# A change to a kernel

A Trainium2 kernel in Tile. Each change is traced through the code before it is run; then its result is given, and at the end why.

## The inputs

From the reference program:

~~~python
D_MODEL = 1024
BATCH = 1
SEQ = 512
DEPTH = 1
GRID_W = 64
CTX_LEN = 256
MIX_WIDTH = D_MODEL
RWKV_WIDTH = MIX_WIDTH // 2
HEAD_SIZE = 64
RWKV_HEADS = RWKV_WIDTH // HEAD_SIZE
FNET_WIDTH = MIX_WIDTH - RWKV_WIDTH
FNET_GROUPS = 8
FNET_GROUP_W = FNET_WIDTH // FNET_GROUPS
DECAY_LORA = 64
ICLR_LORA = 64
GATE_LORA = 128
N_DIR = 2
SHIFT_WIDTH = 3 * RWKV_WIDTH + N_DIR * (DECAY_LORA + ICLR_LORA + GATE_LORA)
IN_WIDTH = SHIFT_WIDTH + FNET_WIDTH
N_EXPERTS = 32
TOP_K = 4
D_FF = D_MODEL
SWIGLU_LIMIT = 7.0
SWIGLU_ALPHA = 1.702
EXPERT_BLOCK = 128
DEEPNORM_ALPHA = (2.0 * DEPTH) ** 0.25
DEEPNORM_BETA = (8.0 * DEPTH) ** -0.25
LN_EPS = 1e-5
GN_EPS = 64e-5
DEPTH_2 = 2
HEAD_DIM = 64
Q_BLOCK = 128
ROPE_THETA = 10000.0
EPS = 1e-6
NSA_HEADS = 8
NSA_KV_GROUPS = 2
NSA_CMP_LEN = 32
NSA_CMP_STRIDE = 16
NSA_CMP_HIDDEN = 128
NSA_SEL_LEN = 64
NSA_SEL_TOPK = 16
NSA_WINDOW = 512
FORCE_SCORE = 1e9
NSA_WIDTH = NSA_HEADS * HEAD_DIM
NSA_KV_WIDTH = NSA_KV_GROUPS * HEAD_DIM
def setup_inputs(seed=0):
    out = dict(first_inputs(seed))
    for name, value in second_inputs(seed + 1).items():
        if name != "x":
            out[name + "_2"] = value
    return out
def setup_inputs(seed=0):
    import zlib
    import numpy as np
    out = dict(_drawn_inputs(seed))
    spreads = {}
    factors = {'c_ctx': 2.88,
     'b_ada': 3.591,
     'w2_decay': 8.0,
     'a0': 3.39,
     'a2_iclr': 3.948,
     'r_k': 7.457,
     'k_k': 5.135,
     'k_a': 5.708,
     'gn_g': 8.0,
     'gn_b': 8.0,
     'b_fno': 8.0,
     'b_router': 8.0,
     'b1': 8.0,
     'b2': 8.0,
     'norm_g_2': 3.075,
     'mem_norm_g_2': 8.0,
     'nsa_q_norm_2': 8.0,
     'nsa_k_norm_2': 8.0,
     'cmp_pe_k_2': 8.0,
     'cmp_pe_v_2': 4.24,
     'fox_q_norm_2': 8.0,
     'fox_k_norm_2': 8.0,
     'mem_q_norm_2': 8.0,
     'mem_k_norm_2': 8.0}
    for name, (base, spread) in spreads.items():
        noise = np.random.default_rng([zlib.crc32(name.encode()), seed]).standard_normal(out[name].shape)
        drawn = base * np.exp(spread * noise) if base else spread * noise
        out[name] = __import__('jax').numpy.asarray(drawn.astype(out[name].dtype))
    for name, factor in factors.items():
        out[name] = (out[name] * factor).astype(out[name].dtype)
    return out
~~~

## The kernel

This version passes the check below. Parts that the changes do not touch are left out, as marked.

~~~python
from contextlib import ExitStack
import numpy as np
import concourse.bass as bass
import concourse.tile as tile
from concourse import mybir
from concourse.masks import make_identity
F = mybir.dt.float32
R = mybir.dt.float32r
I32 = mybir.dt.int32
AF = mybir.ActivationFunctionType
OP = mybir.AluOpType
AX = mybir.AxisListType
# ... lines 13 to 40 left out
def rowbc(ap, n, parts=128):
    return bass.AP(tensor=ap.tensor, offset=ap.offset, ap=[[0, parts], [1, n]])
def rsqrt(nc, x, y, h, t):
    nc.vector.tensor_scalar(y.bitcast(I32), x.bitcast(I32), 1, None, op0=OP.arith_shift_right)
# ... lines 45 to 56 left out
    at = [(round(x[0], 6), j, i, x[1]) if isinstance(x, tuple) else (0, j, i, x) for j, l in enumerate(lists) for i, x in enumerate(l)]
# ... lines 58 to 64 left out
def ahead(loads, parts):
    def step(j):
        def f():
            if j == 0:
                loads[0]()
            if j + 1 < len(loads):
                loads[j + 1]()
            parts[j]()
        return f
    return [step(j) for j in range(len(parts))]
class Blk1:
    def __init__(self, tc, ins, ctx, ident, ones, ps, dram):
        self.tc, self.nc, self.i, self.ps, self.dram = tc, tc.nc, ins, ps, dram
        self.ident, self.ones, self.ctx = ident, ones, ctx
        self.c = ctx.enter_context(tc.tile_pool(name="f1c", bufs=1, side="right"))
# ... lines 80 to 85 left out
        nc, I, c = self.nc, self.i, self.c
# ... lines 87 to 124 left out
    def mod_in(self, tmp):
        nc, I = self.nc, self.i
# ... lines 127 to 129 left out
        sg = tmp.tile([16, 128], F, name="csg")
        nc.scalar.activation(sg, cr, AF.Tanh, scale=0.5)
        nc.vector.tensor_scalar(sg, sg, 0.5, 0.5, op0=OP.mult, op1=OP.add)
        nc.vector.tensor_tensor(cr, cr, sg, op=OP.mult)
        p = self.psum()
        nc.tensor.transpose(p[:, :16], cr, self.ident[:16, :16])
        self.cc = self.c.tile([128, 8, 2], F, name="ccol")
        nc.vector.tensor_copy(self.cc, p[:, :16].rearrange("p (a k) -> p k a", a=2))
    def mod_first(self, wr, pool):
        nc, I, c = self.nc, self.i, self.c
# ... lines 140 to 168 left out
    def mod_rest(self, pool):
        nc, I = self.nc, self.i
        wa = I["w_ada"][0]
        self.modD = self.dram.tile([6, 1024], F, name="modR")
        acc, raw = {}, {}
        def load(q):
            def f():
                h, k = q // 8, q % 8
                w = raw[q] = pool.tile([128, 1024], F, name="mraw", tag="mraw", bufs=2)
                nc.sync.dma_start(w, wa[k * 128:(k + 1) * 128, 2048 + h * 1024:3072 + h * 1024])
            return f
# ... lines 180 to 200 left out
        def fold():
# ... lines 202 to 205 left out
            g1, b1, sh, sc, G, B = (t[:, j] for j in range(6))
# ... lines 207 to 211 left out
        return ahead([load(q) for q in range(32)], [add(q) for q in range(32)])
    def memory(self, pool):
        nc, I = self.nc, self.i
        M = {}
        self.memD = self.dram.tile([128, 8, 256], F, name="memD")
        def load():
            M["x"] = pool.tile([128, 2, 1024], F, name="memx")
            nc.sync.dma_start(M["x"], I["mem_2"][0].rearrange("(t p) n -> p t n", p=128))
            M["T"] = pool.tile([128, 8, 256], F, name="memT")
# ... lines 221 to 250 left out
    def front(self):
        tc, nc, I, c = self.tc, self.nc, self.i, self.c
        self.x0 = self.dram.tile([512, 1024], F, name="x0D")
        with tc.tile_pool(name="fh", bufs=1) as hp, tc.tile_pool(name="ft", bufs=1) as tmp, tc.tile_pool(name="fw", bufs=2) as wp:
# ... lines 255 to 258 left out
            with tc.tile_pool(name="fx", bufs=1) as xp, tc.tile_pool(name="fwa", bufs=4) as wr:
# ... lines 260 to 265 left out
                for t in range(6):
                    src = I["x"][0][t * 128:(t + 1) * 128, :] if t < 4 else I["ctx"][0][(t - 4) * 128:(t - 3) * 128, :]
# ... lines 268 to 337 left out
            def later(dst, src):
                todo.append(lambda: nc.sync.dma_start(dst, src))
            def group(c0, n, ctx, evac):
                def load(j):
                    def f():
                        cs = slice(c0 + j * 128, c0 + j * 128 + 128)
                        raw = raws[c0, j] = wp.tile([128, 8, 128], F, name="wraw")
                        nc.sync.dma_start(raw, w[:, cs].rearrange("(k p) n -> p k n", p=128))
                    return f
                def part(j):
                    def f():
                        raw = raws[c0, j]
                        hi = wp.tile([128, 8, 128], R, name="whi")
# ... lines 351 to 421 left out
            parts = ahead(sum([g[0] for g in gs], []), sum([g[1] for g in gs], []))
# ... lines 423 to 438 left out
        ss = pool.tile([128, 4, 768], F, name="kn")
# ... lines 440 to 451 left out
    def open_wkv(self):
        tc, nc, I = self.tc, self.nc, self.i
# ... lines 454 to 457 left out
        wc = self.wA = self.ctx.enter_context(tc.tile_pool(name="wA", bufs=1, side="right", reuse_waits="tile"))
# ... lines 459 to 469 left out
    def wkv(self):
        tc, nc = self.tc, self.nc
        get = self.get
        self.xa.append(self.keep(tc.tile_pool(name="xa1", bufs=1, reuse_waits="tile")))
        with tc.tile_pool(name="wB", bufs=1, reuse_waits="tile") as wc, tc.tile_pool(name="wx", bufs=2, reuse_waits="tile") as wx:
# ... lines 475 to 497 left out
        return self.wB.tile(shape, F, name=name, tag="t", bufs=self.nt[1])
# ... lines 499 to 501 left out
    def unit(self, u):
# ... lines 503 to 505 left out
        def load():
            for nm, src, on in (("k", self.kD, True), ("kn", self.knD, True), ("r", self.rD, lat)):
                if on:
                    S[nm] = self.tt(nm)
                    nc.sync.dma_start(S[nm].rearrange("p h n t -> p (h n t)"), src[:, u - (6 - src.shape[1])].rearrange("p h d t -> p (h d t)"))
        def lora(i):
            def f():
                w, src, nm = ((self.w2[0], self.lw, "sw"), (self.w2[1], self.la, "a"))[i]
# ... lines 514 to 549 left out
            nc.gpsimd.tensor_tensor(a, a, S["kn"], op=OP.mult)
# ... lines 551 to 555 left out
        def keys3():
            ar = S["ar"] = self.ubuf(u, [128, 4, 2, 4, 2, 64], "ar")
            kn = S["kn"]
# ... lines 559 to 754 left out
    def late_loads(self):
        nc, I = self.nc, self.i
# ... lines 757 to 769 left out
        def two():
# ... lines 771 to 773 left out
    def fourier(self):
        nc, X = self.nc, self.X
        def first():
# ... lines 777 to 823 left out
        nc, I, X = self.nc, self.i, self.X
# ... lines 825 to 835 left out
    def gn(self, u, room, small, done):
# ... lines 837 to 844 left out
        def load(d):
            def f():
                Z["y", d], Z["q", d], Z["v", d], Z["p", d] = room(d)
                nc.sync.dma_start(Z["y", d], self.yD[d][r0:r0 + 128, :])
                nc.sync.dma_start(Z["v", d], self.vtD[d][r0:r0 + 128, :])
                nc.sync.dma_start(Z["p", d].rearrange("p (h t) -> p h t", t=128), self.prD[:, u - 2, :, d, :])
                if d == 0:
                    Z["s"] = small.tile([128, 2, 8], F, name="gns", tag="gns", bufs=2)
            return f
# ... lines 854 to 913 left out
    def gn_end(self, pool, oh, ol, spare):
        nc, I, X = self.nc, self.i, self.X
# ... lines 916 to 926 left out
        loads, body = self.gn(5, room, pool, keep)
# ... lines 928 to 933 left out
        def fetch():
            for f in loads:
                f()
            for u in (3, 4, 2):
                for d in range(2):
                    get(d, u)
# ... lines 940 to 953 left out
    def output(self, rw, gn, W, pool, h2, hT, setup, each):
        nc, I = self.nc, self.i
        fo = self.fo
        fetch, body, turn = gn
# ... lines 958 to 986 left out
        def half(t, p, c2):
# ... lines 988 to 998 left out
        def two(t, j):
# ... lines 1000 to 1046 left out
        xh = pool.tile([128, 1024], F, name="fxh", tag="fxh", bufs=2)
        nc.scalar.activation(xh, x, AF.Identity, scale=r, bias=nb)
        h = h2[:, t]
        for k0 in (0, 4):
# ... lines 1051 to 1073 left out
def sequence():
# ... lines 1075 to 1077 left out
    two = []
    while m:
        two.append([l.pop(0), m.pop(0)] + ([l.pop(0)] if len(l) > len(m) else []))
# ... lines 1081 to 1083 left out
    for i in range(n):
        out += [three[i]] + two[i * len(two) // n:(i + 1) * len(two) // n]
# ... lines 1086 to 1094 left out
        text = "A0 B0 A1 B1 A2 B2 A3 B3 C0 D0 C1 D1 C2 D2 C3 D3 A4 B4 C4 D4 A5 B5 C5 D5"
    return [(int(c) // 4, g["ABCD".index(x)], int(c) % 4) for x, c in text.split()]
class Rows:
# ... lines 1098 to 1104 stand in the diff
        self.par = ctx.enter_context(tc.tile_pool(name="wpar", bufs=parts, side=side, reuse_waits="tile"))
    def load(self, ms, k0, raw=None):
        raw = raw or self.raw.tile([128, self.kn, 512], F, name="wraw")
        kn = raw.shape[1]
        o = 0
        for m in ms:
            n = m.shape[-1]
            self.last = self.nc.sync.dma_start(raw[:, :, o:o + n], m[k0 * 128:(k0 + kn) * 128, :].rearrange("(k p) n -> p k n", p=128))
            o += n
        return raw, o
    def split(self, raw, room=None):
        nc = self.nc
        raw, n = raw
        hi, lo = room or [self.par.tile([128, self.kn, 512], R, name="w" + a) for a in ("hi", "lo")]
        if n < 512:
            nc.scalar.activation(hi[:, :, :n], raw[:, :, :n], AF.Copy)
            nc.vector.tensor_tensor(lo[:, :, :n], raw[:, :, :n], hi[:, :, :n].bitcast(F), op=OP.subtract)
            return hi, lo
        nc.scalar.activation(hi, raw, AF.Copy)
        q = 288
        rw, hw, lw = (t.rearrange("p k n -> p (k n)") for t in (raw, hi, lo))
        m = 512 * raw.shape[1] - q
        nc.vector.tensor_tensor(lw[:, :m], rw[:, :m], hw[:, :m].bitcast(F), op=OP.subtract)
        nc.gpsimd.tensor_tensor(lw[:, m:], rw[:, m:], hw[:, m:].bitcast(F), op=OP.subtract)
# ... lines 1129 to 1140 stand in the diff
            if isplit(j):
                if n >= splits:
# ... lines 1143 to 1150 stand in the diff
def consts_moe():
    p = np.arange(128)
    tri = (p[:, None] < p[None, :]).astype(np.float32)
    e = np.arange(32)
    tie = (e[None, :] < e[:, None]).astype(np.float32)
    first = np.zeros((1, 32), np.float32)
    first[0, 0] = BIG
    iota = np.arange(512, dtype=np.float32)[None, :]
# ... lines 1159 to 1166 stand in the diff
        self.ident, self.ones = ident, ones
        E = ctx.enter_context
        self.c = E(tc.tile_pool(name="mc", bufs=1, side="right", reuse_waits="tile"))
        self.g = E(tc.tile_pool(name="mg", bufs=2, side="right", reuse_waits="tile"))
        self.t = None
# ... lines 1172 to 1174 left out
    def consts(self):
        nc, I, c = self.nc, self.i, self.c
        self.tri = c.tile([128, 128], F, name="mtri")
        nc.sync.dma_start(self.tri, I["m_tri"])
        self.tie = c.tile([32, 32], F, name="mtie")
        nc.sync.dma_start(self.tie, I["m_tie"])
        self.first = c.tile([128, 32], F, name="mfirst")
# ... lines 1182 to 1189 stand in the diff
        nc.gpsimd.tensor_copy(self.rt[:, :, :, 0], self.tokf[:, 0:1, None].to_broadcast([128, 4, 32]))
        nc.gpsimd.tensor_copy(self.rt[:, :, :, 1], self.tokf[:, 1:5, None].to_broadcast([128, 4, 32]))
        self.rt0 = c.tile([128, 4, 1, 2], BF, name="mrt0")
        nc.gpsimd.tensor_copy(self.rt0[:, :, 0, 0], self.tokf[:, 0:1].to_broadcast([128, 4]))
# ... lines 1194 to 1218 stand in the diff
        for k in range(8):
            nc.tensor.matmul(p[:, :32], hT[:, k, t * 128:(t + 1) * 128], self.wr[:, k, :], start=(k == 0), stop=(k == 7))
        lg, mx, ix = self.top
        nc.vector.tensor_tensor(lg[:, t, :], p[:, :32], self.br, op=OP.add)
        nc.vector.max(mx[:, t, :], lg[:, t, :])
        nc.vector.max_index(ix[:, t, :], mx[:, t, :], lg[:, t, :])
    def top_tiles(self, pool):
        self.top = [pool.tile([128, 4, n], dt, name="m" + a) for a, n, dt in (("lg", 32, F), ("mx", 8, F), ("ix", 8, mybir.dt.uint32))]
    def route_first(self, ixf):
# ... lines 1228 to 1230 left out
        nc.vector.tensor_scalar(e0, ixf, 0.0, None, op0=OP.is_equal)
# ... lines 1232 to 1238 left out
        nc.tensor.matmul(p[:, :T], self.tri, s0, start=True, stop=False)
# ... lines 1240 to 1245 left out
        self.idx = c.tile([128, 32 + TWO], I32, name="idxi")
# ... lines 1247 to 1260 left out
    def route(self):
        nc, c, tt = self.nc, self.c, self.t
        T, E = 4, 32
        _, mx, ix = self.top
# ... lines 1265 to 1268 left out
        nc.vector.tensor_copy(ixf, ix[:, :, 0:4].rearrange("p t k -> p k t"))
        self.route_first(ixf)
        nc.vector.tensor_tensor(oh.rearrange("p k t e -> p (k t) e"), self.iota[:, None, :E].to_broadcast([128, 16, E]),
                                ixf.rearrange("p k t -> p (k t)")[:, :, None].to_broadcast([128, 16, E]), op=OP.is_equal)
# ... lines 1273 to 1284 left out
        nc.vector.tensor_tensor(key, cnt, self.first, op=OP.add)
# ... lines 1286 to 1290 left out
        nc.vector.tensor_scalar(tmp, key[:32], own, None, op0=OP.is_equal)
        nc.vector.tensor_tensor(tmp, tmp, self.tie, op=OP.mult)
        nc.vector.tensor_scalar(tm2, key[:32], own, None, op0=OP.is_gt)
        nc.vector.tensor_tensor(tmp, tmp, tm2, op=OP.add)
        rank = tt.tile([32, 1], F, name="rank")
# ... lines 1296 to 1304 stand in the diff
        nc.vector.tensor_scalar(cc, own, float(BIG / 2), None, op0=OP.is_ge)
        nc.vector.scalar_tensor_tensor(cc, cc, -BIG, own, op0=OP.mult, op1=OP.add)
        po = self.psum()
        nc.tensor.matmul(po[0:1, 0:E], self.tokf[:32, 0:1], perm, start=True, stop=True)
        nc.tensor.matmul(po[0:1, E:2 * E], cc, perm, start=True, stop=True)
# ... lines 1310 to 1312 left out
        self.ord = c.tile([1, E], I32, name="ord")
# ... lines 1314 to 1321 left out
        nc.vector.tensor_tensor(ohr.rearrange("p k t e -> p (k t) e"), self.iota[:, None, :E].to_broadcast([128, 16, E]),
                                rk.rearrange("p k t -> p (k t)")[:, :, None].to_broadcast([128, 16, E]), op=OP.is_equal)
# ... lines 1324 to 1328 left out
        before = tt.tile([128, T, E], F, name="selb")
# ... lines 1330 to 1334 left out
        nc.tensor.matmul(pp[:, :T * E], self.tri, flat(selr), start=True, stop=False)
# ... lines 1336 to 1341 left out
        self.later = (oh, mv, ohr, pos)
# ... lines 1343 to 1355 left out
    def gates(self):
        nc, c, x_, gt = self.nc, self.c, self.x, self.gt
        ohr = self.later[2]
        T, E = 4, 32
        big = x_.tile([128, 4, T, E], F, name="gk", tag="ot", bufs=5)
        nc.gpsimd.tensor_tensor(big.rearrange("p k t e -> p (k t) e"), ohr.rearrange("p k t e -> p (k t) e"), gt.rearrange("p k t -> p (k t)")[:, :, None].to_broadcast([128, 16, E]), op=OP.mult)
        g = x_.tile([128, T, E], F, name="Gr", tag="ot", bufs=5)
# ... lines 1363 to 1365 left out
        for q in range(3):
            nc.vector.tensor_copy(self.rt[:, :, :, 2 + q], g)
            if q < 2:
                nc.vector.tensor_tensor(g, g, self.rt[:, :, :, 2 + q], op=OP.subtract)
    def gate_sums(self):
        nc, c, x_, gt = self.nc, self.c, self.x, self.gt
        oh = self.later[0]
        T, E = 4, 32
        nc.gpsimd.tensor_tensor(oh.rearrange("p k t e -> p (k t) e"), oh.rearrange("p k t e -> p (k t) e"), gt.rearrange("p k t -> p (k t)")[:, :, None].to_broadcast([128, 16, E]), op=OP.mult)
        G = x_.tile([128, T, E], F, name="Gd", tag="ot", bufs=5)
# ... lines 1376 to 1383 left out
    def pick(self, row, name, pool, tag):
        nc, c = self.nc, self.c
        ohr = self.later[2]
        big = pool.tile([128, 4, 4, 32], F, name="pk", tag=tag, bufs=12)
        for k in range(4):
            nc.gpsimd.tensor_tensor(big[:, k], ohr[:, k], row, op=OP.mult)
        sl = c.tile([128, 4, 4], F, name=name)
        nc.vector.tensor_reduce(sl.rearrange("p k t -> p (k t)"), big.rearrange("p k t e -> p (k t) e"), axis=AX.X, op=OP.add)
# ... lines 1392 to 1398 stand in the diff
            src = (self.posm if posm is None else posm)[:, t, r0:r0 + n]
            if start:
# ... lines 1401 to 1407 stand in the diff
        nc = self.nc
        p = self.psum()
        w = c1 - c0
        for r in range(n):
            for t in range(4):
                nc.tensor.matmul(p[:, r * w:(r + 1) * w], hot[t][:, r, :], (self.rt if posm is None else self.rt0)[:, t, r0 + r, c0:c1], start=(t == 0), stop=(t == 3))
# ... lines 1414 to 1416 left out
    def tokens(self, v, dst, dsti):
        self.nc.vector.scalar_tensor_tensor(dst, v[:, :, 1], 128.0, v[:, :, 0], op0=OP.mult, op1=OP.add)
        if dsti is not None:
# ... lines 1420 to 1423 left out
    def gather(self, hD, idx, n=128):
        nc, x_ = self.nc, self.x
        x = x_.tile([128, 1024], F, name="xg", tag="xg", bufs=self.gbufs)
        self.last = nc.gpsimd.indirect_dma_start(out=x[:n], out_offset=None, in_=hD, in_offset=bass.IndirectOffsetOnAxis(ap=idx, axis=0))
        return x
    def rows_tiles(self, name, n, split=True, bufs=None):
        m = 2 if n == 128 and split else 1
        return Rows([self.x.tile([128, 8, 128], R if split else F, name=name, tag=name, bufs=bufs or self.tbufs) for _ in range(m)], n, split)
    def transposed(self, src, n, x, k0):
# ... lines 1433 to 1435 left out
        for k in range(n):
            nc.tensor.transpose(p[:, k * m:(k + 1) * m], src[:m, k * 128:(k + 1) * 128], self.ident[:m, :m])
# ... lines 1438 to 1440 left out
        if x.split:
            lo = x.tiles[1][:, k0:k0 + n] if m == 128 else x.tiles[0][:, k0:k0 + n, m:]
            nc.vector.tensor_tensor(lo, v, hi.bitcast(F), op=OP.subtract)
    def mm_part(self, ps, x, w, k0, first, last, kn=None):
        nc = self.nc
        kn = kn or self.W.kn
        for k in range(kn):
            s, e = first and k == 0, last and k == kn - 1
# ... lines 1449 to 1453 left out
            two = len(x.tiles) == 2
            nc.tensor.matmul(ps, a, hi[:, k], start=s, stop=False)
            nc.tensor.matmul(ps, a, lo[:, k], start=False, stop=e and not two)
            if two:
                nc.tensor.matmul(ps, x.tiles[1][:, k0 + k], hi[:, k], start=False, stop=e)
    def swiglu(self, ps, act, c, tag=None):
        nc, x_ = self.nc, self.x
        m = act.n
        if m == 64:
            t = x_.tile([64, 512], F, name="us", tag="us", bufs=3)
            nc.scalar.activation(t, ps[64:128], AF.Copy)
# ... lines 1465 to 1473 stand in the diff
        nc.vector.scalar_tensor_tensor(ln[:m], ln[:m], 1.0, gl[:m], op0=OP.add, op1=OP.mult)
        nc.gpsimd.tensor_tensor(ln[:m], ln[:m], sg[:m], op=OP.mult)
        self.todo.append((self.now + LATE, tag, lambda: self.transposed(ln, 2, act, 2 * c)))
    def put_off(self, tag, f):
        self.late.append((self.now + LATE, tag, f))
    def tick(self):
        self.now += 1
        while self.late and self.late[0][0] <= self.now:
            self.late.pop(0)[2]()
    def flush(self, n=1):
        for _ in range(n):
# ... lines 1485 to 1489 left out
    def need(self, tag=None):
        while any(tag is None or t == tag for _, t, _ in self.late):
            self.late.pop(0)[2]()
        while any(tag is None or t == tag for _, t, _ in self.todo):
            self.todo.pop(0)[2]()
    def plan(self, before):
        nc, kn = self.nc, self.W.kn
# ... lines 1497 to 1499 left out
        def reg(r):
            if r not in regs:
                with self.tc.issue_after(self.W.last.ins):
                    regs[r] = nc.values_load(self.ord[0:1, r:r + 1], engines=[ET.SP], min_val=0, max_val=31)
            return regs[r]
        def ew(r):
            if len(self.W.loads) > len(first) + self.W.nraw:
# ... lines 1507 to 1510 left out
            e = reg(r)
            return w1[bass.ds(e, 1)].rearrange("a k n -> (a k) n"), w2[bass.ds(e, 1)].rearrange("a k n -> (a k) n")
# ... lines 1513 to 1518 stand in the diff
        self.tbufs, self.abufs, self.gbufs = 5, 6, 2
        kn = self.W.kn
# ... lines 1521 to 1526 left out
        def groups():
            done, out = {0}, []
            for r in sum(seq, []):
# ... lines 1530 to 1532 left out
                while n < 4 and r + n < 32 and CAP[r + n] == CAP[r]:
                    n += 1
                done |= set(range(r, r + n))
                out.append((r, n, 0))
                if CAP[r] > 128:
                    out.append((r, n, 128))
            return out
        def fetch(r):
            assert all(b in self.ready for b, _, _ in blocks(r)), r
            xg[r] = [self.gather(hD, idx[:m, b:b + 1], m) for b, _, m in blocks(r)]
        def unpack(r):
            xs[r] = []
            for x, (_, _, m) in zip(xg[r], blocks(r)):
                p = self.rows_tiles("x", m, not whole(r))
                for k0 in (0, 4):
                    self.todo.append((self.now, r, lambda x=x, p=p, k0=k0: self.transposed(x[:, k0 * 128:(k0 + 4) * 128], 4, p, k0)))
                xs[r].append(p)
        def up(r, cc):
            x = xs[r]
# ... lines 1552 to 1564 stand in the diff
                    begin.pop()()
            for j, p in enumerate(ps):
                self.put_off(r, lambda j=j, p=p: self.swiglu(p, acts[r][j], cc, r))
        ys = {}
        def down(r, cc):
            bl = blocks(r)
            if cc == 0:
                self.need(r)
            y = ys[r, cc] = [[x_.tile([128, 512], R, name="y", tag="y", bufs=12) for _ in range(2 if m == 128 else 1)] for _, _, m in bl]
            ps = [self.psum() for _ in bl]
            for k0 in range(0, 8, kn):
                w = self.W.next()
                for p, a in zip(ps, acts[r]):
                    self.mm_part(p, a, w, k0, k0 == 0, k0 + kn == 8)
                self.flush(1)
            def full(p, y, g):
                nc.scalar.activation(y[0], p, AF.Copy, scale=g)
                nc.vector.scalar_tensor_tensor(y[1], p, g, y[0].bitcast(F), op0=OP.mult, op1=OP.subtract)
            def half(p, y, g):
                u = x_.tile([64, 512], F, name="us", tag="us", bufs=3)
                nc.scalar.activation(u, p[64:128], AF.Copy, scale=g[64:128])
                nc.vector.scalar_tensor_tensor(u, p[0:64], g[0:64], u, op0=OP.mult, op1=OP.add)
                def parts():
                    nc.scalar.activation(y[0][0:64], u, AF.Copy)
                    nc.vector.tensor_tensor(y[0][64:128], u, y[0][0:64].bitcast(F), op=OP.subtract)
                self.put_off(None, parts)
            for p, yy, (b, _, m) in zip(ps, y, bl):
                self.put_off(None, lambda f=full if m == 128 else half, p=p, y=yy, b=b: f(p, y, gate[:, b:b + 1]))
# ... lines 1593 to 1632 left out
        self.W.ahead(self.W.nraw, 2)
        acts = {}
        every = [(g, p) for g in seq for p in order(g)]
        first, last = {}, {}
        for n, (_, (a, r, cc)) in enumerate(every):
            if a == 0:
                first.setdefault(r, n)
                last[r] = n
        ranks = sorted(first, key=lambda r: first[r])
        at = [[] for _ in every]
        tiles, rows, unp = [], [], {0: -1}
        for r in ranks:
# ... lines 1645 to 1649 left out
            if r:
                unp[r] = max([first[r] - 3, 1] + [last[q] + 1 for q in old])
                get = max([first[r] - 9, 0 if r == seq[0][1] else 2] + [unp[q] + 1 for q in oldr])
                assert get < first[r] and unp[r] <= first[r], r
                at[min(unp[r], first[r])].append(lambda r=r: unpack(r))
                at[min(get, unp[r])].insert(0, lambda r=r, q=oldr: (self.need(q[-1]) if q else None, fetch(r)))
        with self.tc.high_priority():
            fetch(0)
            unpack(0)
            self.need(0)
        fetched = self.last.ins
        self.choice()
        for t in range(4):
# ... lines 1663 to 1668 stand in the diff
        def begin():
            with self.tc.issue_after(fetched):
                self.gates()
# ... lines 1672 to 1674 left out
        begin, left = [begin], []
        for n, (g, (a, r, cc)) in enumerate(every):
            if left:
                left.pop()()
# ... lines 1679 to 1684 left out
            if a == 0:
                if cc == 0:
                    self.need(r)
                    acts[r] = [self.rows_tiles("a", m, not whole(r), self.abufs) for _, _, m in blocks(r)]
                up(r, cc)
            else:
                down(r, cc)
# ... lines 1692 to 1694 left out
            if (n in (1, 2, 3) or n % 3 == 2 and n > 3) and gs:
                left.append(prepare(*gs.pop(0)))
            if a == 1 and r == [q for b, q, h in order(g) if (b, h) == (1, cc)][-1]:
                ready = [(y, b) for r in g for y, (b, _, _) in zip(ys[r, cc], blocks(r))]
# ... lines 1699 to 1704 left out
    def count_over(self):
        nc, c, I = self.nc, self.c, self.i
        lim = c.tile([1, 32, 4], F, name="lim")
# ... lines 1708 to 1712 left out
        toti = c.tile([1, 1], I32, name="ovti")
        nc.vector.tensor_copy(toti, tot)
        self.toti = toti
    def overflow(self, hD):
        tc, nc, x_, c, I = self.tc, self.nc, self.x, self.c, self.i
        ov = self.ov
        ne = nc.values_load(self.toti[0:1, 0:1], min_val=0, max_val=128)
        def part(m, k0):
            raw, hi, lo = (x_.tile([128, 1, 512], dt, name="wo", tag="y", bufs=12) for dt in (F, R, R))
            return self.W.split(self.W.load([m], k0, raw), (hi, lo))
        with tc.If(ne > 0):
            yD = self.dram.tile([32 * 512, 1024], F, name="yO")
            z = x_.tile([128, 1024], F, name="z", tag="a", bufs=self.abufs)
# ... lines 1726 to 1728 left out
            ia = c.tile([128, 32, 4], I32, name="ia")
# ... lines 1730 to 1733 left out
            iD = self.dram.tile([128, 128], I32, name="iD")
            nc.sync.dma_start(iD.rearrange("i p -> p i"), ia.rearrange("p r j -> p (r j)"))
            tab = x_.tile([1, 128, 2], F, name="tab", tag="ot", bufs=5)
            nc.vector.tensor_copy(tab[:, :, 0], ov)
            nc.vector.tensor_copy(tab[:, :, 1].rearrange("p (r j) -> p r j", j=4), self.ordf[:, 0, :, None].to_broadcast([1, 32, 4]))
            tabi = x_.tile([1, 128, 2], I32, name="tabi", tag="ot", bufs=5)
            nc.vector.tensor_copy(tabi, tab)
# ... lines 1741 to 1752 stand in the diff
                    for k0 in (0, 4):
                        self.transposed(x[:, k0 * 128:(k0 + 4) * 128], 4, xp, k0)
                    w1 = I["w1"][0][bass.ds(e, 1)].rearrange("a k n -> (a k) n")
                    w2 = I["w2"][0][bass.ds(e, 1)].rearrange("a k n -> (a k) n")
                    for cc in range(4):
                        br = x_.tile([1, 512], F, name="brow", tag="us", bufs=3)
                        nc.sync.dma_start(br, I["b1"][0][bass.ds(e, 1), cc * 512:(cc + 1) * 512])
                        p = self.psum()
                        nc.tensor.matmul(p, self.ones[0:1, :], br, start=True, stop=False)
                        for k0 in range(8):
                            self.mm_part(p, xp, part(w1[:, cc * 512:(cc + 1) * 512], k0), k0, False, k0 == 7, 1)
                        self.swiglu(p, ap, cc)
                        self.need()
                    y = x_.tile([128, 1024], F, name="yo", tag="a", bufs=self.abufs)
                    for cc in range(2):
                        p = self.psum()
                        for k0 in range(8):
                            self.mm_part(p, ap, part(w2[:, cc * 512:(cc + 1) * 512], k0), k0, k0 == 0, k0 == 7, 1)
                        nc.scalar.activation(y[:, cc * 512:(cc + 1) * 512], p, AF.Copy)
                    nc.sync.dma_start(yD.rearrange("(i p) d -> i p d", p=128)[bass.ds(i, 1)].rearrange("a p d -> (a p) d"), y)
            row = c.tile([128, 4, 32], F, name="rowo")
# ... lines 1774 to 1781 stand in the diff
            nc.vector.tensor_copy(slot, self.pick(row, "slotf", x_, "y"))
            for t in range(4):
                self.add_rows(yD, slot, gto, t)
    def biases(self):
# ... lines 1786 to 1788 left out
        def piece(t, cc):
            def f():
                p = self.psum()
                s = slice(cc * 512, (cc + 1) * 512)
# ... lines 1793 to 1795 left out
        return [piece(t, cc) for t in range(4) for cc in range(2)]
# ... lines 1797 to 1806 left out
    def run(self, acc, x1, gt2):
        self.acc = acc
        with self.tc.tile_pool(name="mx", bufs=2, reuse_waits="tile") as self.x:
# ... lines 1810 to 1817 left out
def consts2():
    T = 512
    half = 32
# ... lines 1821 to 1832 left out
    tri = (q <= k).astype(np.float32)
# ... lines 1834 to 1852 left out
class Blk2:
    def __init__(self, tc, ins, ctx, ident, ones, W, dram, xa, memD, memg):
        self.tc, self.nc, self.i, self.W, self.dram = tc, tc.nc, ins, W, dram
        self.ident, self.ones = ident, ones
        E = ctx.enter_context
        self.xa, self.memD, self.memg = xa, memD, memg
        self.b1 = E(tc.tile_pool(name="b2b1", bufs=1, reuse_waits="tile"))
        self.b2 = E(tc.tile_pool(name="b2b2", bufs=2, reuse_waits="tile"))
        self.ps = E(tc.tile_pool(name="b2ps", bufs=1, space=PSUM, reuse_waits="tile"))
        self.late = []
        self.got = {}
    def consts(self):
        nc, I, c = self.nc, self.i, self.b1
        def load(name, shape, src):
            t = c.tile(shape, F, name=name)
            nc.sync.dma_start(t, src)
            return t
        self.cmask = load("cmask", [128, 512], I["c_cmask"])
        self.tri = load("tri", [128, 128], I["c_tri"])
# ... lines 1872 to 1875 left out
        nc, I, c = self.nc, self.i, self.b1
# ... lines 1877 to 1887 left out
        I = self.i
# ... lines 1889 to 1911 left out
    def parts(self, ws):
# ... lines 1913 to 1920 left out
        for _, f in pieces:
# ... lines 1922 to 1926 left out
    def gemm(self, x, tiles, evac, kch=8, n=512):
        nc, kn = self.nc, self.W.kn
# ... lines 1929 to 1956 left out
        nc.vector.tensor_tensor(lo, v, hi.bitcast(F), op=OP.subtract)
# ... lines 1958 to 1984 left out
    def q_pair(self, src, bufs=4):
# ... lines 1986 to 2008 left out
        nc.vector.tensor_tensor(kl, p, kh.bitcast(F), op=OP.subtract)
# ... lines 2010 to 2085 left out
    def x_tile(self, t):
        return [self.b1.tile([128, 8, 128], R, name=f"x{a}{t}", tag=f"x{a}{t}") for a in "hl"]
# ... lines 2088 to 2109 left out
    def mem_prep(self, l, slots):
        nc = self.nc
        M = {}
        def load():
            M["x"] = self.S(slots[0], "memx", shape=(8, 256))
            nc.sync.dma_start(M["x"], self.memD)
            M["p"] = [self.S(slots[1 + a], "mem" + "hl"[a], R, (2, 8, 128)) for a in range(2)]
# ... lines 2117 to 2156 left out
    def start(self, acc, x2):
        nc, I, b2 = self.nc, self.i, self.b2
# ... lines 2159 to 2161 left out
        for r, src in ((g, I["ln2_g"][0]), (b, I["ln2_b"][0]), (self.grow, I["norm_g_2"][0])):
# ... lines 2163 to 2188 left out
        A, B = [rT[j] for j in (0, 1, 4, 7)], [rT[j] for j in (2, 3, 5, 6, 8, 9, 10, 11)]
# ... lines 2190 to 2192 left out
    def layer(self, l, dst):
        nc, I, b1, b2 = self.nc, self.i, self.b1, self.b2
# ... lines 2195 to 2261 left out
        def parts(key):
# ... lines 2263 to 2527 left out
        def ev_ns(t, p):
            sg = b2.tile([128, 512], F, name="sgn", tag="sq")
# ... lines 2530 to 2548 left out
        src = self.xD
# ... lines 2550 to 2578 left out
def build(tc, i, out, stop=None, dbg=None):
    nc=tc.nc
    with ExitStack() as top:
        E=top.enter_context
        pc=E(tc.tile_pool(name="top",bufs=1))
# ... lines 2584 to 2589 left out
        xa=[E(tc.tile_pool(name="xa0",bufs=1,side="right"))]
        with ExitStack() as one:
            ps=lambda n: tc.tile_pool(name=n,bufs=1,space=bass.MemoryType.PSUM,reuse_waits="tile")
# ... lines 2593 to 2598 left out
            W=Weights(tc,one,side="right")
# ... lines 2600 to 2602 left out
            with ps("ps2") as b.ps, tc.tile_pool(name="ho",bufs=1,reuse_waits="tile") as ho:
# ... lines 2604 to 2606 left out
                with tc.tile_pool(name="op",bufs=1,reuse_waits="tile") as op:
# ... lines 2608 to 2611 left out
                with tc.tile_pool(name="mt",bufs=1,reuse_waits="tile") as m.t:
# ... lines 2613 to 2620 left out
        with ExitStack() as two:
            W=Weights(tc,two,raw=3,parts=3,side="right")
# ... lines 2623 to 2643 left out
~~~

## The check

Each version is built for the chip and then run in the instruction-level simulator with its race detector on. The run must end, and the outputs must be finite and agree with the reference within bounds. A version can fail by a data race, a semaphore race, a deadlock, NaN or inf, wrong values, a read of memory that it has not written, or a refusal by the build. The simulator fills memory that was never written with NaN and refuses most reads of bytes that still belong to an earlier tile. Tile gives a tile its slot at its first write; tiles of one tag take their slots in the order in which the code first writes them, while other ready work may be reordered; a deadlock over slots is found when the kernel is built. The race detector takes semaphore waits and drains, with what follows from them, as order. Queue order serves between TensorE's matmuls and transposes, except in the row-tile case below; on another engine it does not order a compute instruction's write after an earlier compute instruction's read, whatever the distance. It also counts as data races, when nothing orders them, two engines on one PSUM bank and 32-partition quadrant, reads included; two matmuls from different row tiles of one tiling mode into one bank and quadrant; and two Pool instructions in which different Q7 cores both read or both write the same 16 partitions, the cores being counted from each operand's start partition. A wait on an engine's compute instruction covers its earlier compute instructions. Most reads of SBUF or PSUM bytes last written under another tensor's name are refused, padding included.

## Change 1, to the kernel above

~~~diff
--- before.py
+++ after.py
@@ -1098,7 +1098,7 @@
     def __init__(self, tiles, n, split):
         self.tiles, self.n, self.split = tiles, n, split
 class Weights:
-    def __init__(self, tc, ctx, raw=7, parts=4, kn=2, side="left"):
+    def __init__(self, tc, ctx, raw=8, parts=4, kn=2, side="left"):
         self.tc, self.nc, self.kn = tc, tc.nc, kn
         self.nraw, self.nsplit = raw, parts - 1
         self.raw = ctx.enter_context(tc.tile_pool(name="wraw", bufs=raw, side=side, reuse_waits="tile"))
@@ -1129,12 +1129,20 @@
         return hi, lo
     def stream(self, parts):
         self.parts, self.loads, self.splits, self.used = parts, [], [], 0
-    reach = 4
+    reach, free = 4, True
+    limit = None
     def ahead(self, loads, splits):
-        while len(self.loads) < min(self.used + loads, len(self.parts)):
-            m, k0 = self.parts[len(self.loads)][:2]
-            self.loads.append(self.load(m(), k0))
         isplit = lambda j: self.parts[j][-1] is not False
+        def fetch():
+            top = min(len(self.parts), self.limit or len(self.parts))
+            while len(self.loads) < top:
+                j = len(self.loads)
+                q = j - self.nraw
+                if j >= self.used + loads if loads else q >= 0 and q >= (len(self.splits) if isplit(q) else self.used):
+                    break
+                m, k0 = self.parts[j][:2]
+                self.loads.append(self.load(m(), k0))
+        fetch()
         n = sum(isplit(j) for j in range(self.used, len(self.splits)))
         while len(self.splits) < min(len(self.loads), self.used + self.reach):
             j = len(self.splits)
@@ -1143,8 +1151,9 @@
                     break
                 n += 1
             self.splits.append(self.split(self.loads[j]) if isplit(j) else self.loads[j][0])
+        fetch()
     def next(self, splits=None):
-        self.ahead(self.nraw, self.nsplit if splits is None else splits)
+        self.ahead(0 if self.free else self.nraw, self.nsplit if splits is None else splits)
         out = self.splits[self.used]
         self.used += 1
         return out
@@ -1159,8 +1168,7 @@
     tok = np.stack([p.astype(np.float32)] + [np.full(128, t, np.float32) for t in range(4)], 1)
     caps = np.array([CAP], np.float32)
     lim = np.array([[float(max(128 * j, CAP[r])) if 128 * (j + 1) > CAP[r] else 1e6 for r in range(32) for j in range(4)]], np.float32)
-    two = np.concatenate([iota[:, :64], iota[:, :64]], 1)
-    return {"m_cap": caps, "m_tri": tri, "m_tie": tie, "m_first": first, "m_iota": iota, "m_two": two, "m_tok": tok, "m_lim": lim}
+    return {"m_cap": caps, "m_tri": tri, "m_tie": tie, "m_first": first, "m_iota": iota, "m_tok": tok, "m_lim": lim}
 class Moe:
     def __init__(self, tc, ins, ctx, ident, ones, W, ps, dram, small):
         self.tc, self.nc, self.i, self.W, self.ps, self.dram = tc, tc.nc, ins, W, ps, dram
@@ -1182,8 +1190,6 @@
         nc.sync.dma_start(self.first, rowbc(I["m_first"], 32))
         self.iota = c.tile([128, 512], F, name="miota")
         nc.sync.dma_start(self.iota, rowbc(I["m_iota"], 512))
-        self.two = c.tile([128, 128], F, name="mtwo")
-        nc.sync.dma_start(self.two, rowbc(I["m_two"], 128))
         self.tokf = c.tile([128, 5], F, name="mtokf")
         nc.sync.dma_start(self.tokf, I["m_tok"])
         self.rt = c.tile([128, 4, 32, 5], BF, name="mrt")
@@ -1194,25 +1200,25 @@
         nc.gpsimd.tensor_copy(self.rt0[:, :, 0, 1], self.tokf[:, 1:5])
         self.br = c.tile([128, 32], F, name="mbr")
         nc.sync.dma_start(self.br, rowbc(I["b_router"][0:1, :], 32))
-        self.cap = c.tile([128, 32], F, name="mcap")
-        nc.sync.dma_start(self.cap, rowbc(I["m_cap"], 32))
         self.wr = c.tile([128, 8, 32], F, name="mwr")
         nc.sync.dma_start(self.wr, I["w_router"][0].rearrange("(k p) e -> p k e", p=128))
     def consts2(self, pool):
         nc, I, c = self.nc, self.i, self.c
-        self.halves = [c.tile([64, 128], R, name=f"mhalf{a}") for a in range(2)]
-        self.b1 = c.tile([64, 2048], R, name="mb1")
-        zero = pool.tile([64, 128], F, name="mz", tag="mz", bufs=1)
+        self.halves = [[c.tile([128, 128], R, name=f"mhalf{a}{b}") for b in range(2)] for a in range(2)]
+        self.b1 = c.tile([128, 1024], R, name="mb1")
+        zero = pool.tile([128, 1024], F, name="mb1r", tag="fxh", bufs=2)[:, :128]
         nc.gpsimd.memset(zero, 0.0)
-        for t in self.halves:
+        self.perm = c.tile([128, 2, 32], R, name="permr")
+        nc.gpsimd.tensor_copy(self.perm.rearrange("p c e -> p (c e)"), zero[:, :64])
+        for t in self.halves[0] + self.halves[1]:
             nc.gpsimd.tensor_copy(t, zero)
         for a in range(2):
             t = pool.tile([128, 1024], F, name="mb1r", tag="fxh", bufs=2)
             s = slice(a * 1024, (a + 1) * 1024)
-            t = t[0:32]
-            nc.sync.dma_start(t, I["b1"][0][:, s])
-            nc.scalar.activation(self.b1[0:32, s], t, AF.Copy)
-            nc.gpsimd.tensor_tensor(self.b1[32:64, s], t, self.b1[0:32, s].bitcast(F), op=OP.subtract)
+            p = slice(a * 64, a * 64 + 32)
+            nc.sync.dma_start(t[p], I["b1"][0][:, s])
+            nc.scalar.activation(self.b1[p], t[p], AF.Copy)
+            nc.gpsimd.tensor_tensor(self.b1[a * 64 + 32:a * 64 + 64], t[p], self.b1[p].bitcast(F), op=OP.subtract)
     def logits(self, t, hT):
         nc = self.nc
         p = self.psum()
@@ -1296,9 +1302,8 @@
         nc.vector.tensor_reduce(rank, tmp, axis=AX.X, op=OP.add)
         perm = tt.tile([32, E], F, name="perm")
         nc.vector.tensor_scalar(perm, self.iota[:32, :E], rank, None, op0=OP.is_equal)
-        self.perm = c.tile([64, E], R, name="permr")
-        nc.vector.tensor_copy(self.perm[0:32], perm)
-        nc.vector.tensor_copy(self.perm[32:64], perm)
+        for a in range(4):
+            nc.vector.tensor_copy(self.perm[a * 32:a * 32 + 32, a // 2], perm)
         dr = tt.tile([32, E], F, name="drank")
         nc.vector.tensor_scalar(dr, self.ident[:32, :32], rank, None, op0=OP.mult)
         cc = tt.tile([32, 1], F, name="ccol")
@@ -1392,7 +1397,8 @@
         return sl
     def hots(self, r0, n, start, two, posm=None):
         nc = self.nc
-        iob = (self.two if two else self.iota)[:, None, :128].to_broadcast([128, n, 128])
+        a = 2 if two else 1
+        iob = self.iota[:, None, None, :128 // a].to_broadcast([128, n, a, 128 // a])
         hot = []
         for t in range(4):
             h = self.g.tile([128, 4, 128], BF, name="hot", tag="hot", bufs=4)
@@ -1401,7 +1407,7 @@
                 s2 = self.g.tile([128, 8], F, name="hots", tag="hots", bufs=4)
                 nc.vector.tensor_scalar(s2[:, :n], src, -float(start), None, op0=OP.add)
                 src = s2[:, :n]
-            nc.vector.tensor_tensor(h[:, :n], iob, src[:, :, None].to_broadcast([128, n, 128]), op=OP.is_equal)
+            nc.vector.tensor_tensor(h[:, :n].rearrange("p n (a j) -> p n a j", a=a), iob, src[:, :, None, None].to_broadcast([128, n, a, 128 // a]), op=OP.is_equal)
             hot.append(h)
         return hot
     def index(self, hot, r0, n, c0, c1, posm=None):
@@ -1465,9 +1471,9 @@
             nc.vector.tensor_tensor(t, t, ps[0:64], op=OP.add)
             ps = t
         v = ps.rearrange("p (n a) -> p n a", a=2)
-        gl = x_.tile([128, 256], F, name="gl", tag="gl", bufs=2)
+        gl = x_.tile([128, 256], F, name="gl", tag="gl", bufs=3)
         ln = x_.tile([128, 256], F, name="ln", tag="ln", bufs=3)
-        sg = x_.tile([128, 256], F, name="sg", tag="sgm", bufs=2)
+        sg = x_.tile([128, 256], F, name="sg", tag="gl", bufs=3)
         nc.vector.tensor_scalar(gl[:m], v[:, :, 0], 7.0, None, op0=OP.min)
         nc.vector.tensor_scalar(ln[:m], v[:, :, 1], -7.0, 7.0, op0=OP.max, op1=OP.min)
         nc.scalar.activation(sg[:m], gl[:m], AF.Sigmoid, scale=1.702)
@@ -1513,6 +1519,7 @@
         def parts(r, a, cc):
             return [(lambda: [ew(r)[a][:, cc * 512:(cc + 1) * 512]], k0, not whole(r)) for k0 in range(0, 8, kn)]
         first = [(lambda m=m: [m], k0) for m, k0 in before]
+        self.W.free, self.W.limit = False, len(first) + 7
         self.W.stream(first + sum([parts(r, a, cc) for g in sequence() for a, r, cc in order(g)], []))
     def experts(self, hD, x1, gt2):
         nc, x_, c, I = self.nc, self.x, self.c, self.i
@@ -1552,13 +1559,14 @@
             ps = [self.psum() for _ in x]
             half = self.halves[where[r]]
             if cc == 0 and not whole(r):
-                nc.gpsimd.tensor_copy(half[:, 0:64], self.perm[:, r:r + 1].bitcast(F).to_broadcast([64, 64]))
+                for a in range(2):
+                    nc.gpsimd.tensor_copy(half[a][:, 0:64], self.perm[:, a, r:r + 1].bitcast(F).to_broadcast([128, 64]))
             for k0 in range(0, 8, kn):
                 w = self.W.next()
                 for p, xx in zip(ps, x):
                     if k0 == 0:
-                        pm = half if xx.n == 64 else self.perm[:, r:r + 1].to_broadcast([64, 128])
-                        nc.tensor.matmul(p, pm, self.b1[:, cc * 512:(cc + 1) * 512], start=True, stop=False)
+                        pm = half[cc // 2] if xx.n == 64 else self.perm[:, cc // 2, r:r + 1].to_broadcast([128, 128])
+                        nc.tensor.matmul(p, pm, self.b1[:, cc % 2 * 512:(cc % 2 + 1) * 512], start=True, stop=False)
                     self.mm_part(p, xx, w, k0, False, k0 + kn == 8)
                 self.flush(1)
                 if begin and k0 == 2:
@@ -1663,6 +1671,7 @@
             for a in range(2):
                 nc.scalar.activation(self.acc[t][:, a * 512:(a + 1) * 512], self.iota, AF.Copy, scale=0.0)
         self.overflow(hD)
+        self.W.limit, self.W.free = None, True
         gs = groups()
         where = {r: min(sum(not whole(q) for q in g[:j]), 1) for g in seq for j, r in enumerate(g)}
         ots = {}
@@ -1741,12 +1750,12 @@
             tD = self.dram.tile([128, 2], I32, name="tD")
             nc.sync.dma_start(tD, tabi.rearrange("p i a -> p (i a)").rearrange("p (i a) -> (p i) a", a=2))
             with tc.For_i(0, 128, 1) as i:
-                te = x_.tile([1, 2], I32, name="te", tag="te", bufs=1)
+                te = x_.tile([1, 2], I32, name="te", tag="ix", bufs=1)
                 nc.sync.dma_start(te, tD[bass.ds(i, 1), :])
                 on = nc.values_load(te[0:1, 0:1], min_val=0, max_val=1)
                 with tc.If(on > 0):
                     e = nc.values_load(te[0:1, 1:2], engines=[ET.SP], min_val=0, max_val=31)
-                    ix = x_.tile([128, 1], I32, name="ix", tag="ix", bufs=1)
+                    ix = x_.tile([128, 1], I32, name="ix", tag="te", bufs=1)
                     nc.sync.dma_start(ix, iD[bass.ds(i, 1), :].rearrange("a p -> p a"))
                     x = self.gather(hD, ix[:, 0:1])
                     xp, ap = [self.rows_tiles("a", 128, bufs=self.abufs) for _ in range(2)]
@@ -1774,8 +1783,10 @@
             offs = c.tile([128, 32], F, name="offs")
             nc.vector.tensor_scalar(offs, self.iota[:, :32], 512.0, None, op0=OP.mult)
             nc.vector.tensor_tensor(row, self.later[3], offs[:, None, :].to_broadcast([128, 4, 32]), op=OP.add)
+            cap = x_.tile([128, 32], F, name="mcap", tag="te", bufs=1)
+            nc.sync.dma_start(cap, rowbc(I["m_cap"], 32))
             over = c.tile([128, 4, 32], F, name="over")
-            nc.vector.tensor_tensor(over, self.later[3], self.cap[:, None, :].to_broadcast([128, 4, 32]), op=OP.is_ge)
+            nc.vector.tensor_tensor(over, self.later[3], cap[:, None, :].to_broadcast([128, 4, 32]), op=OP.is_ge)
             gto = self.pick(over, "gto", x_, "y")
             nc.vector.tensor_tensor(gto, gto, self.gt, op=OP.mult)
             slot = c.tile([128, 4, 4], I32, name="sloti")
~~~

### Trace

**Step 1. Inventory of the diff, in order.**
- `Weights.__init__`: default `raw` 7→8, pool `wraw`. `nraw` follows it.
- `ahead`/`next`: a nested `fetch` run twice, new `free` and `limit`. `free` mode gates load j on part j−nraw.
- `consts_moe`, `consts`: `m_two`, `self.two` and `self.cap` go.
- `consts2`: four `mhalf` tiles [128,128]; `b1` [64,2048]→[128,1024]; `perm` moves here as [128,2,32]; `zero` takes tag `fxh`; tag `mz` goes.
- `route`: four copies into `perm`.
- `hots`: 4-D broadcast views of `iota`.
- `swiglu`: `sg` joins tag `gl` (3 bufs).
- `plan`/`experts`: `free` and `limit` are set, then reset.
- `up`: the bias matmul uses K=128.
- `overflow`: tags `te`/`ix` swap; `cap` is loaded locally under tag `te`.

**Step 2. Space.** Bytes per partition.
- A `wraw` tile is 2·512·4 = 4096, so the pool grows by 4096.
- Pool `mc`: `two` −512, `cap` −128, `mhalf` 2·512→4·512 = +1024, `b1` 8192→4096 = −4096, `perm` 128→256 = +128. The sum is −3584.
- During output, `mz` also goes: −512. The net is 4096−3584−512 = 0.
- During the experts, `gl` plus `sgm` is 2·1024+2·1024→3·1024 = −1024, and tag `te` grows to 128 from its 32-byte padding: about +96. The net is about −416.
- During `mt` the net is +512. The total of that phase cannot be formed from the printed lines. `mt` follows the closed `op`, and 512 is small.

No overrun can be shown.

**Step 3. Can a load be emitted before its slot can become free?** Slots are 8, so load j needs one of the earlier tiles released; the code gates it on q=j−8.
- In `free` mode at used=0: j=0..7 have q<0 and load. j=8 has q=0; if `len(self.splits)` is 0 the loop breaks. Up to three splits are then emitted under `nsplit` 3, and the second `fetch` loads j=8,9,10. The readers of raw tiles 0..2 (ACT, DVE, Pool in `split`) are already in the code by then.
- For an unsplit part the readers are matmuls. The test is `q >= self.used`, and `self.used += 1` comes after `ahead` in `next`. So q<used means an earlier call returned it, and `mm_part` followed in the same trip of `up` or `down`.
- The loop breaks at the first failing q, so every older tile has passed too.
- Middle trip, used=20, among unsplit parts (16–23): q must be below 20, so j reaches 27. At the end `top` caps j at `len(self.parts)`.

Each load waits only on instructions traced earlier, so no slot cycle arises.

**Step 4. Does `next` always find `splits[used]`?** In `free` mode, when earlier parts are consumed, j=used gives q=used−8, which is both <used and <len(splits). It is therefore loaded, and then split. Before the experts `limit = len(first) + 7` exceeds every used<len(first), so the cap does not starve it. In the second block `raw=3` and `nsplit` 2: three loads, two splits, two more loads; the same argument holds.

**Step 5. Does the deeper pool fetch an expert before its rank is known?** The old lookahead at used=len(first) reached len(first)+7. The new limit stops at that count while `nraw` is 8. `self.W.limit, self.W.free = None, True` comes after `self.overflow(hD)`, so the first load after the overflow has the same j as before. `regs` is initialised in omitted lines. The prefetch test in `ew` uses `nraw` and acts one part later; `e = reg(r)` still covers an unfetched register. Nothing earlier than the old reach reads `self.ord`.

**Step 6. Bias arithmetic.** `b1` rows 0–31 hold hi and 32–63 lo of columns 0–1023; rows 64–95 and 96–127 hold the same for 1024–2047. `perm[a*32:a*32+32, a//2]` is filled for a=0,1 in plane 0 (rows 0–63) and a=2,3 in plane 1 (rows 64–127); all else is the Pool zero copy. For cc=3: plane 1, columns 512–1023 of `b1`, i.e. global 1536–2047, which is right. For cc=0: plane 0, columns 0–511. Rows of the wrong half multiply zero by finite `b1`. For n=64 `half[cc // 2]` has the column in 0:64 and zeros in 64:128, so summing the two output halves counts the bias once.

**Step 7. Unwritten bytes in these operands?** `zero` is a 128-column slice, and the memset covers all of that slice. Each `mhalf` is copied whole. `perm` (64 floats) is covered by `zero[:, :64]` before the route copies. `b1`: ACT writes rows 0–31 and 64–95, Pool writes 32–63 and 96–127. `t[p]` is read only on the partitions that the DMA fills. All bytes have a writer under their own name.

**Step 8. `fxh` with three tiles of `consts2` and two slots.** In `consts2`, `zero` is first, then two `t`. The second `t` needs a slot released, such as that of `zero`, whose last readers are the Pool copies traced before the loop. No circular wait follows.

**Step 9. Pool cores.** The a=1 subtraction reads from partition 64 and writes from 96, so by operand starts cores 0–1 serve both. The preceding full-height copies use cores 4–7 there. Is that an unordered pair? If the second `t` takes `zero`'s slot, its DMA waits for those copies, ACT waits for the DMA, and Pool waits for ACT. For a=0 the form (read 0–31, write 32–63) stands unchanged from the passing version, but now follows taller copies; partitions 32–63 had the same core pairing before. The two subtractions use cores 0–1 on disjoint partitions. No other printed Pool instruction writes `b1`. The later `half` copies start at 0 on both sides, after `perm` has passed through DVE. The remaining doubt is small.

**Step 10. `hots`.** With `two`, a=2 gives `iota` 0..63 twice, equal to the old constant; with a=1, 0..127. The operands have three free dims: `iob` steps [0,0,1], `src` [1,0,0], output [128,64,1] for a=2. The Trainium skill describes tensor_tensor's layout as three 3-D patterns, with the partition count carried separately, so these fit.

**Step 11. `gl` ring.** The order is gl1, sg1, gl2, sg2. `sg2` waits for gl1, last read by the multiply into `ln` of the first call. `gl3` waits for sg1, last read by Pool, or for gl2, last read by the multiply into `ln` of the second call. All these readers precede in the code.

**Step 12. Overflow.** `te` and `ix` still have separate one-slot tags. `cap` follows the loop's `ix` in tag `te`, is DMA-filled on all 128 partitions, and then read by DVE. `m_cap` is still in the returned dict. The printed lines show no other reader of `self.cap` or `self.two`; omitted lines cannot be judged.

**Step 13. Weighing.** No certain fault was found. The riskiest new access is the deeper load into a `wraw` slot, closed by `q >= (len(self.splits) if isplit(q) else self.used)`. Next come the Pool write of `b1` rows 96–127 and the unseen `mt` total. A pass is forecast.

Verdict before the run: it passes the check (chance of passing: 79 in 100).

### Result

The version passed the check. It also gave the right result on a Trainium2 chip.

## Why change 1 passed

A near version deadlocked:

~~~text
DeadlockException: Deadlock detected!
Tile mhalf0_5880 (needed by I-5889, InstTensorCopy from kernel.py::1216) is waiting for a slot of tag 'mhalf0' (without tag= or offset=, a tile's tag is its name) of pool 'mc' (bufs=1); all of that tag's slots are held by mhalf0_5879.
Tile mhalf1_5882 (needed by I-5891, InstTensorCopy from kernel.py::1216) is waiting for a slot of tag 'mhalf1' (without tag= or offset=, a tile's tag is its name) of pool 'mc' (bufs=1); all of that tag's slots are held by mhalf1_5881.
[cut]
~~~

From that version to this one (the hunks that bear on the fault; 3 others are left out):

~~~diff
--- before.py
+++ after.py
@@ -1201,13 +1201,11 @@
         self.br = c.tile([128, 32], F, name="mbr")
         nc.sync.dma_start(self.br, rowbc(I["b_router"][0:1, :], 32))
-        self.cap = c.tile([128, 32], F, name="mcap")
-        nc.sync.dma_start(self.cap, rowbc(I["m_cap"], 32))
         self.wr = c.tile([128, 8, 32], F, name="mwr")
         nc.sync.dma_start(self.wr, I["w_router"][0].rearrange("(k p) e -> p k e", p=128))
     def consts2(self, pool):
         nc, I, c = self.nc, self.i, self.c
-        self.halves = [[c.tile([128, 128], R, name=f"mhalf{a}") for _ in range(2)] for a in range(2)]
+        self.halves = [[c.tile([128, 128], R, name=f"mhalf{a}{b}") for b in range(2)] for a in range(2)]
         self.b1 = c.tile([128, 1024], R, name="mb1")
-        zero = pool.tile([128, 128], F, name="mz", tag="mz", bufs=1)
+        zero = pool.tile([128, 1024], F, name="mb1r", tag="fxh", bufs=2)[:, :128]
         nc.gpsimd.memset(zero, 0.0)
         self.perm = c.tile([128, 2, 32], R, name="permr")
~~~

`self.halves` holds four tiles that must all stay live. `consts2` fills them at once, and `up` later writes `half[a][:, 0:64]` and multiplies by `half[cc // 2]`, whose planes serve different column halves of the bias. They come from pool `mc`, made with `bufs=1`. The message states the rule: without `tag=` or `offset=`, a tile's tag is its name, so with `bufs=1` two such tiles of one name share one slot.

The line that keeps this right is `name=f"mhalf{a}{b}"`, which gives four names, four tags and four slots.

The near version wrote `name=f"mhalf{a}") for _ in range(2)`, so four tiles shared two tags. The build stopped with `mhalf0_5880`, needed by I-5889, waiting for a slot held by `mhalf0_5879`; `mhalf1_5882` and `mhalf1_5881` are the same pair for a=1. I-5889 is an InstTensorCopy, likely `nc.gpsimd.tensor_copy(t, zero)`. The holder can be released only after its last access, which includes the expert matmuls in `up`. Those stand after the blocked copy in the code, and the build found that the wait never ends. The rest of the message is cut. The other printed lines that differ (`cap`, `zero`) are not named in the printed part, and three hunks are left out.

The trace in hindsight. No step decided this risk: steps 1 and 2 counted four `mhalf` tiles and step 7 took each as written, but none asked whether their tags differ in a one-slot pool. The pass was reached by checking other places.

Step 3 walks a case that the planned stream does not meet at its start: "In `free` mode at used=0: j=0..7" and "the second `fetch` loads j=8,9,10". `plan` sets `self.W.free` to False before `self.W.stream`, and with `loads` = 8 the fetch stops at j=8 until `used` advances. Slots stay safe there, since j < used+8 means j−8 was consumed.

The space doubt of step 2, the Pool doubt of step 9 and the prefetch of step 5 are settled for this run. Steps 2, 5 and 12 rested partly on left-out lines.

To carry over. When a change multiplies tiles made in a comprehension from a `bufs=1` pool, check that every tile that stays live has its own tag (without `tag=` or `offset=`, its name), or that their tag has a slot for each through `bufs=`, not just that the bytes fit.
